# A change to a kernel

A Trainium2 kernel in raw Bass. Each change is traced through the code before it is run; then its result is given, and at the end why.

## The inputs

From the reference program:

~~~python
D_MODEL = 1024
BATCH = 1
SEQ = 1024
DEPTH = 1
CHUNK = 64
HEAD_DIM = 64
A_Q_HEADS = 8
A_KV_HEADS = 2
A_GROUP = A_Q_HEADS // A_KV_HEADS
A_WINDOW = 128
A_BAND = A_WINDOW // CHUNK
B_HEADS = 8
B_LEFT_CHUNKS = 8
B_BAND = B_LEFT_CHUNKS + 1
B_REL_CLIP = 256
T5_BUCKETS = 32
T5_MAX_DIST = 128
D_FF = 4 * D_MODEL
EPS = 1e-6
SCALE = HEAD_DIM ** -0.5
NEG = -1e30
A_Q_W = A_Q_HEADS * HEAD_DIM
A_KV_W = A_KV_HEADS * HEAD_DIM
B_W = B_HEADS * HEAD_DIM
MIX_W = A_Q_W + B_W
IN_W = A_Q_W + 2 * A_KV_W + 3 * B_W
kernel_name = "hybrid_swa_sink_chunked_relbias_block"
_drawn_inputs = setup_inputs
def setup_inputs(seed: int = 0) -> dict:
    key = jax.random.key(seed)
    ks = jax.random.split(key, 14)
    f32 = jnp.float32
    nrm = lambda k, shp, sc: jax.random.normal(k, shp, f32) * sc
    return {
        "x": nrm(ks[0], (BATCH, SEQ, D_MODEL), 1.0),
        "w_in": nrm(ks[1], (DEPTH, D_MODEL, IN_W), D_MODEL ** -0.5),
        "b_in": nrm(ks[2], (DEPTH, IN_W), 0.02),
        "w_out": nrm(ks[3], (DEPTH, MIX_W, D_MODEL), MIX_W ** -0.5),
        "sinks": nrm(ks[4], (DEPTH, A_Q_HEADS), 0.5),
        "t5_bias": nrm(ks[5], (T5_BUCKETS, A_Q_HEADS), 0.2),
        "rel_table": nrm(ks[6], (DEPTH, 2 * B_REL_CLIP + 1, B_HEADS), 0.2),
        "g_pre_mix": 1.0 + nrm(ks[7], (DEPTH, D_MODEL), 0.05),
        "g_post_mix": 1.0 + nrm(ks[8], (DEPTH, D_MODEL), 0.05),
        "g_pre_mlp": 1.0 + nrm(ks[9], (DEPTH, D_MODEL), 0.05),
        "g_post_mlp": 1.0 + nrm(ks[10], (DEPTH, D_MODEL), 0.05),
        "w_up": nrm(ks[11], (DEPTH, D_MODEL, D_FF), D_MODEL ** -0.5),
        "w_down": nrm(ks[12], (DEPTH, D_FF, D_MODEL), D_FF ** -0.5),
    }
def setup_inputs(seed=0):
    import zlib
    import numpy as np
    out = dict(_drawn_inputs(seed))
    spreads = {}
    factors = {'sinks': 8.0}
    for name, (base, spread) in spreads.items():
        noise = np.random.default_rng([zlib.crc32(name.encode()), seed]).standard_normal(out[name].shape)
        drawn = base * np.exp(spread * noise) if base else spread * noise
        out[name] = __import__('jax').numpy.asarray(drawn.astype(out[name].dtype))
    for name, factor in factors.items():
        out[name] = (out[name] * factor).astype(out[name].dtype)
    return out
~~~

## The kernel

This version passes the check below. Parts that the changes do not touch are left out, as marked.

~~~python
import math
from contextlib import ExitStack
import numpy as np
import concourse.bass as bass
from concourse import mybir
P = 128
D = 1024
SEQ = 1024
T = SEQ // P
KT = D // P
HD = 64
FF = 4 * D
# ... lines 13 to 18 left out
NCH = FF // FC
FIRST_TILES = 3
FILL_TILES = 10
VW = 640
VH = VW // 2
A_STEPS = 4 * T
STEPS = 8 * T
V_HALVES = 2 * (T - 2)
# ... lines 27 to 44 stand in the diff
STEPS2 = 7 * NCH
DOWN_LOADS = [(0, c) for c in range(NCH)] + [(k, c) for c in range(NCH) for k in (2, 1)]
LOADED = {kc: n for n, kc in enumerate(DOWN_LOADS)}
RING = 4
A_KEYS, B_KEYS = 2, 5
LA, LB = 384, 768
F32 = mybir.dt.float32
F32R = mybir.dt.float32r
ALU = mybir.AluOpType
ACT = mybir.ActivationFunctionType
def slot_of(t):
# ... lines 56 to 61 stand in the diff
    return {5: 1, 6: 3, 7: 3, 4: 4, 3: 5}[p] + part
def chunk_made(c):
    return max(MADE[c, p] for p in STEADY)
def keys_of(n):
    return min(n % T + 1, A_KEYS if n < A_STEPS else B_KEYS)
# ... lines 67 to 76 left out
def step_of(triple):
    return min(n for n in range(STEPS) if filled(n) > triple)
# ... lines 79 to 88 left out
        return [(0, nk, True), (nk, nk, False)]
    return [(0, 4, True), (4, 4, True), (8, 2, False)]
def chunks_until(n):
    return sum(len(chunks_of(m)) for m in range(n))
def chunk_banks():
# ... lines 94 to 100 stand in the diff
def copied(n, c):
    by_act = chunks_of(n)[c][2]
    return sum(d[2] == by_act for m in range(n) for d in chunks_of(m)) + sum(d[2] == by_act for d in chunks_of(n)[:c + 1])
def copies(n, by_act):
    return sum(c[2] == by_act for m in range(n + 1) for c in chunks_of(m))
CHUNK_BANKS = chunk_banks()
# ... lines 107 to 114 left out
def build(nc, x, w_in, b_in, w_out, sinks, t5, rel, g_pre_mix, g_post_mix, g_pre_mlp, g_post_mlp,
# ... lines 116 to 120 left out
    def sem(name):
        return ctx.enter_context(nc.semaphore(name))
    with ctx:
# ... lines 124 to 169 left out
        mixr_hi = sb("mixr_hi", 144, [P, 2, KT, P], F32R)
        mixr_lo = sb("mixr_lo", 152, [P, 2, KT, P], F32R)
        gy = sb("gy", 200, [P, D])
        raw = unit("raw", 92, [P, 2, KT, P])
        b_raw, b_lo = ({p: unit(f"{n}{p}", u, [P, KH, HALF], dt) for p, u in ((3, 48), (5, 52), (6, 56), (7, 60), (4, 84))}
# ... lines 175 to 182 stand in the diff
        stage = [unit(f"stage{m}", 64 + m, [P, HALF]) for m in range(8)]
        A11, A12, A22, S1, S2, S3, S4, A21 = stage
        p1s = unit("p1s", 102, [P, HALF])
        u2 = unit("u2", 100, [P, HALF])
# ... lines 187 to 337 left out
        s_y = sem("y_ready")
# ... lines 339 to 352 left out
        s_ts = sem("t3_t4_formed")
        s_bhi = sem("group1_hi_parts_ready")
        s_blo = sem("group1_lo_parts_ready")
        s_up = [sem(f"up_landed{n}") for n in range(2)]
# ... lines 357 to 362 stand in the diff
        s_u3 = sem("u3_combined")
        s_u4 = sem("u4_combined")
        s_c = {m: sem(f"c{m}_combined") for m in (11, 12, 21, 22)}
        s_u = {m: sem(f"u{m}_squared") for m in (11, 12, 21, 22)}
# ... lines 367 to 394 left out
        def up_bank(c, p):
            return ps[:, BANKS[MADE[c, p] - 1], :]
# ... lines 397 to 401 left out
        def rstd(dve, chain, done, ss, std, var, ya, rs):
            nc.vector.tensor_scalar(var, ss, 1.0 / D, EPS, ALU.mult, ALU.add).then_inc(chain, 1)
            nc.vector.reciprocal(ya, std).then_inc(chain, 1)
            dve.wait_ge(chain, done + 2)
            nc.vector.tensor_tensor(rs, ya, ya, ALU.mult).then_inc(chain, 1)
            dve.wait_ge(chain, done + 3)
            nc.vector.tensor_tensor(rs, rs, var, ALU.mult).then_inc(chain, 1)
            dve.wait_ge(chain, done + 4)
            nc.vector.tensor_scalar(rs, rs, -0.5, 1.5, ALU.mult, ALU.add).then_inc(chain, 1)
            dve.wait_ge(chain, done + 5)
            nc.vector.tensor_tensor(rs, rs, ya, ALU.mult).then_inc(chain, 1)
# ... lines 413 to 415 left out
        def _(sp):
# ... lines 417 to 510 left out
            sp.dma_start(up_raw[0][:], w_up[0]).then_inc(s_up[0], 16)
            sp.wait_ge(s_pv, STEPS)
# ... lines 513 to 515 left out
            for pos in range(T):
                s, t = pos % 2, ORDER[pos]
                if pos == T - 2:
                    sp.wait_ge(s_mh, T)
                    sp.wait_ge(s_ml, T)
                    sp.dma_start(up_raw[1][:], w_up[1]).then_inc(s_up[1], 16)
# ... lines 522 to 528 left out
            for c in range(NCH):
                if c == NCH - 1:
                    sp.wait_ge(s_prod, chunk_made(c - 1))
# ... lines 532 to 535 left out
                elif c == NCH - 2:
# ... lines 537 to 543 left out
                if c + 2 < NCH:
                    sp.wait_ge(s_wlo[c % 2], weights_at(c, 3))
                    sp.dma_start(up_raw[c % 2][:], w_up[c + 2]).then_inc(s_up[c % 2], 16)
                if c == NCH - 1:
                    sp.wait_ge(s_prod, MADE[c, 2])
                    for r in range(4, 9):
                        sp.dma_start(w11[r][:], w_down[r, :, 0, 0:HALF]).then_inc(s_w11[2 if r < 6 else 3], 16)
                sp.wait_ge(s_u[11], c + 1)
                sp.dma_start(u_dram[0, c], A11[:]).then_inc(s_ust[0], 16)
                sp.wait_ge(s_u[22], c + 1)
                sp.dma_start(u_dram[2, c], A22[:]).then_inc(s_ust[2], 16)
# ... lines 555 to 557 left out
                else:
                    sp.wait_ge(s_u[21], c + 1)
                    sp.dma_start(u_dram[1, c], A12[:]).then_inc(s_ust[1], 16)
# ... lines 561 to 569 left out
            sp.wait_ge(s_prod, len(SEQUENCE))
            loaded = 0
            for n in range(RING, STEPS2):
# ... lines 573 to 581 left out
                if n == RING:
                    sp.wait_ge(s_u[21], NCH)
                    sp.dma_start(u_dram[1, NCH - 1], A12[:]).then_inc(s_ust[1], 16)
# ... lines 585 to 608 left out
        def _(pool):
# ... lines 610 to 615 left out
            for lo, hi, b in t5_runs():
                last = nc.gpsimd.tensor_scalar(arow[:, lo:hi], t5row[:, b:b + 1].to_broadcast([8, hi - lo]),
                                               -1.0, None, ALU.mult)
            last.then_inc(s_rows, 1)
            nc.gpsimd.tensor_scalar(brow[:, 0:384], relrow[:, 0:1].to_broadcast([8, 384]), -1.0, None,
                                    ALU.mult)
            nc.gpsimd.tensor_scalar(brow[:, 384:LB], relrow[:, 1:385], -1.0, None, ALU.mult
                                    ).then_inc(s_rows, 1)
            for p in range(8):
                s = p % 2
                pool.wait_ge(s_bl[s], 32 * (p // 2 + 1))
                if p < 4:
                    nc.gpsimd.memset(bias_a[0:64, s, :, 0:64], -NEG)
                    nc.gpsimd.memset(bias_a[0:64, s, :, 192:256], -NEG)
                    nc.gpsimd.memset(bias_a[64:128, s, :, 0:128], -NEG).then_inc(s_bm, 1)
# ... lines 631 to 653 stand in the diff
                if c >= 1:
                    for m in (3, 4, 5, 6):
                        pool.wait_ge(s_ust[m], 16 * c)
                nc.gpsimd.tensor_tensor(S1[:], A21[:], A22[:], ALU.add).then_inc(s_usum, 1)
                pool.wait_ge(s_usum, 4 * c + 1)
                nc.gpsimd.tensor_tensor(S2[:], S1[:], A11[:], ALU.subtract).then_inc(s_usum, 1)
# ... lines 660 to 670 stand in the diff
            u_sums(NCH - 2)
            u_sums(NCH - 1)
        @block.scalar
        def _(act):
            load_first_weights(act, 0)
            act.wait_ge(s_ch1, 1)
            nc.scalar.activation(spare[:, 2:3], epsc, ACT.Sqrt).then_inc(s_warm, 1)
            def square(k):
# ... lines 679 to 681 left out
                nc.scalar.activation((sq[:, k % 2] if k else sumsq[:].rearrange("p t n -> p (t n)")),
                                     xraw[:, k].rearrange("p t n -> p (t n)"), ACT.Square).then_inc(s_sq, 1)
# ... lines 684 to 690 left out
            for k in range(KT):
# ... lines 692 to 694 left out
                nc.scalar.activation(x_hi[:, k], two(6), ACT.Copy, scale=g1[:, k:k + 1]).then_inc(s_xhi, 1)
                if k:
                    first_hi(k)
                for n in SQUARES[k]:
# ... lines 699 to 705 stand in the diff
                e, h = half_tile(i)
                act.wait_ge(s_et, i + 1)
                if e == 0:
                    act.wait_ge(s_rowst, 32)
                elif e in USERS:
# ... lines 711 to 723 left out
            def copy_chunk(n, c):
# ... lines 725 to 727 left out
                dst, src = chunk_copy(n, c)
                nc.scalar.activation(dst, src, ACT.Copy).then_inc(s_pta, 1)
            def exp(n, hh):
# ... lines 731 to 738 left out
                src, dst = (score_a, prob_a) if n < A_STEPS else (prob_b, prob_b)
                nc.scalar.activation(dst[:, slot, c0:], src[:, slot, c0:], ACT.Exp, bias=nmax[:, slot:slot + 1], scale=-1.0,
# ... lines 741 to 751 left out
            for n in range(STEPS + 3):
                if n >= 6 and n % 4 == 2:
                    store_mix((n - 6) // 4)
                if 1 <= n < LATE:
                    copy_chunk(n - 1, 0)
                if n < STEPS:
                    for hh in range(2):
                        exp(n, hh)
                if 1 <= n <= STEPS:
                    for c in range(0 if n >= LATE else 1, len(chunks_of(n - 1))):
# ... lines 762 to 766 left out
                for j in range(FILL_TILES):
                    if split_step(j) == n:
                        act.wait_ge(s_win[j % 2], 32 + 16 * (j // 2))
                        nc.scalar.activation(wf_hi[j % 2][:], w_raw[j % 2][:], ACT.Copy).then_inc(s_whi0, 1)
# ... lines 771 to 777 stand in the diff
                j = ORDER[pos]
                act.wait_ge(s_t2, pos + 1)
                if j == 0:
                    act.wait_ge(s_ml, 4)
# ... lines 782 to 795 left out
            def transposed(pos):
                if ORDER[pos] < 4:
                    group0_hi(pos)
                else:
                    group1_b22(pos)
            def b_hi_part(p, part):
                cols = (slice(0, 256), slice(256, 512), slice(0, 512))[part]
                tiles = (2, 4, 4)[part]
                if p == 3:
                    act.wait_ge(s_b22, tiles)
                elif p == 5:
                    act.wait_ge(s_tt1, tiles)
                elif p == 6:
                    act.wait_ge(s_ts2, tiles)
                else:
                    act.wait_ge(s_ts, 2 * tiles)
                nc.scalar.activation(b_hi[p][:, :, cols], b_raw[p][:, :, cols], ACT.Copy).then_inc(s_bhi, 1)
            def w_hi(c, ps_):
                s = c % 2
                w = up_raw[s]
                for p in ps_:
                    if p in (1, 2, 4):
# ... lines 818 to 824 stand in the diff
                    nc.scalar.activation(wc_hi[s][p][:], src, ACT.Copy).then_inc(s_whi[s], 1)
            def out_norm(pos, between, before_h):
                s = pos % 2
                act.wait_ge(s_y, pos + 1)
                nc.scalar.activation(two(6), two(2 * s), ACT.Square, accum_out=ss2[:, s:s + 1]).then_inc(s_ssq, 1)
                act.wait_ge(s_ssq, 2 * pos + 1)
                nc.scalar.activation(std2[:, s:s + 1], ss2[:, s:s + 1], ACT.Sqrt, bias=epsc, scale=1.0 / D
                                     ).then_inc(s_std2, 1)
                between()
                act.wait_ge(s_x1, pos + 1)
                nc.scalar.activation(two(6), xr[:, s], ACT.Square, accum_out=ss2[:, 2 + s:3 + s]).then_inc(s_ssq, 1)
                act.wait_ge(s_ssq, 2 * pos + 2)
                nc.scalar.activation(std2[:, 2 + s:3 + s], ss2[:, 2 + s:3 + s], ACT.Sqrt, bias=epsc, scale=1.0 / D
                                     ).then_inc(s_std2, 1)
                before_h()
                act.wait_ge(s_ch2, STEP * (2 * pos + 2))
                nc.scalar.activation(hs[:, s], xr[:, s], ACT.Copy, scale=rs2[:, 2 + s:3 + s]).then_inc(s_h, 1)
            def nothing():
# ... lines 843 to 850 left out
            for pos in range(T - 2):
                out_norm(pos, lambda: next_tiles(pos), nothing)
            def first_weights():
                transposed(T - 3)
                act.wait_ge(s_wofree, 1)
                w_hi(0, (1, 2))
                w_hi(1, (1, 2))
# ... lines 858 to 887 stand in the diff
                    w_hi(c + 1, WEIGHTS)
            def square_group0(t):
                act.wait_ge(s_yev, 13 + t)
                if t:
                    act.wait_ge(s_ssf, t)
                nc.scalar.activation(dump[:], y[:, t], ACT.Square, accum_out=ss1[:, t:t + 1]).then_inc(s_ssf, 1)
# ... lines 894 to 896 left out
            def square_d1(b):
# ... lines 898 to 900 left out
                nc.scalar.activation(dump[:, 0:HALF], y[:, 4 + b, HALF:D], ACT.Square, accum_out=ssb[:, b:b + 1]
                                     ).then_inc(s_ssh, 1)
            def last_root(b):
                act.wait_ge(s_yev, 25 + b)
                act.wait_ge(s_ssf, 4 + b)
                nc.scalar.activation(dump[:, 0:HALF], y[:, 4 + b, 0:HALF], ACT.Square, accum_out=ss1[:, 4 + b:5 + b]
# ... lines 907 to 910 left out
            for n in range(STEPS2):
# ... lines 912 to 919 left out
                elif q < 3:
# ... lines 921 to 925 left out
                if c < 4 and q in (1, 3, 4):
                    act.wait_ge(s_dn, NCH * q)
                    if q == 1:
                        dst = y[:, 4 + c, 0:HALF]
                    elif q == 3:
                        dst = y[:, c, HALF:D]
                    else:
                        act.wait_ge(s_yev, 5 + c)
                        dst = y[:, 4 + c, HALF:D]
                    nc.scalar.activation(dst, down_bank(q - 1, c), ACT.Copy).then_inc(s_ycp, 1)
                if q == 5 and 8 <= c < 12:
                    square_group0(c - 8)
                elif q == 5 and c == 12:
                    root_group0()
                elif q == 6 and 8 <= c < 12:
# ... lines 941 to 945 left out
        def _(dve):
            nc.vector.memset(epsc, EPS).then_inc(s_ch1, 1)
            def value_lo(k):
                dve.wait_ge(s_wvhi, k + 1)
                nc.vector.tensor_tensor(wv_lo[k][:], wv_raw[k][:], wv_hi[k][:].bitcast(F32), ALU.subtract
                                        ).then_inc(s_wvlo, 1)
            def first_lo(k):
                dve.wait_ge(s_w1hi, k + 1)
                nc.vector.tensor_tensor(w1_lo[:, k], w1_raw[:, k], w1_hi[:, k].bitcast(F32), ALU.subtract
                                        ).then_inc(s_w1lo, 1)
            def add_squares(k):
# ... lines 957 to 960 left out
                nc.vector.tensor_tensor(total, total, sq[:, k % 2], ALU.add).then_inc(s_acc, 1)
            dve.wait_ge(s_g1, 16)
            for k in range(KT):
# ... lines 964 to 966 left out
                nc.vector.scalar_tensor_tensor(out=x_lo[:, k], in0=two(6), scalar=g1[:, k:k + 1],
                                               in1=x_hi[:, k].bitcast(F32), op0=ALU.mult, op1=ALU.subtract).then_inc(s_xlo, 1)
                if k:
                    first_lo(k)
# ... lines 971 to 979 stand in the diff
                    dve.wait_ge(s_id, 2)
# ... lines 981 to 988 stand in the diff
            nc.vector.tensor_scalar(sink, sink, -1.0, None, ALU.mult).then_inc(s_sink, 1)
            value_lo(4)
            def tile_scaled(i):
                e, h = half_tile(i)
                if i < 2 * FIRST_TILES:
                    dve.wait_ge(s_first, i + 1)
                    bank = 2 * e + h
                else:
                    dve.wait_ge(s_fill, V_HALVES + i - 2 * FIRST_TILES + 1)
                    bank = 4 + i % 2
                if i >= 2:
                    dve.wait_ge(s_elo, i - 1)
                nc.vector.scalar_tensor_tensor(out=tmp[:, i % 2], in0=ps[:, bank, :], scalar=(1.0 if is_key(e) else -SCALE),
                                               in1=rrow[:, h * 512:h * 512 + 512], op0=ALU.mult, op1=ALU.mult
                                               ).then_inc(s_et, 1)
            def tile_lo(i):
# ... lines 1005 to 1010 left out
                elif e in USERS:
                    dve.wait_ge(s_qk, USERS[e])
                nc.vector.scalar_tensor_tensor(out=lo[:, cols], in0=tmp[:, i % 2], scalar=bias_of(e),
                                               in1=hi[:, cols].bitcast(F32), op0=ALU.add, op1=ALU.subtract).then_inc(s_elo, 1)
            def values(t, b, bank):
                cols = slice(b * VH, b * VH + VH)
                nc.vector.scalar_tensor_tensor(out=v_tok[:, t, cols], in0=ps[:, bank, 0:VH], scalar=rs1[:, t:t + 1],
                                               in1=bv[:, cols], op0=ALU.mult, op1=ALU.add).then_inc(s_vst, 1)
# ... lines 1019 to 1021 left out
            for i in range(2 * FIRST_TILES):
                if i < 3:
                    value_lo(5 + i)
# ... lines 1025 to 1032 left out
            def scores(n):
# ... lines 1034 to 1043 left out
                elif n >= 2 and group_a:
                    dve.wait_ge(s_exp, 2 * (n - 1))
                elif n >= 2:
# ... lines 1047 to 1049 left out
                for hh in range(2):
# ... lines 1051 to 1056 left out
                    nc.vector.tensor_tensor_reduce(
                        (score_a if group_a else prob_b)[:, slot, c0:c1], score_of(n, hh),
                        (bias_a if group_a else bias_b)[:, p % 2, hh, c0:c1], 1.0,
                        sink[:, p + 4 * hh:p + 4 * hh + 1] if group_a else 3.0e38, ALU.add, ALU.min,
                        nmax[:, slot:slot + 1]).then_inc(s_nm, 1)
            def normalize(n, hh):
# ... lines 1063 to 1070 left out
                nc.vector.tensor_scalar(prob_of(n, hh)[:, c0:c1], prob_of(n, hh)[:, c0:c1], rinv[:, at:at + 1],
                                        None, ALU.mult).then_inc(s_p, 1)
            def copy_chunk(n, c):
# ... lines 1074 to 1076 left out
                dst, src = chunk_copy(n, c)
                nc.vector.tensor_copy(dst, src).then_inc(s_ptd, 1)
# ... lines 1079 to 1082 left out
            def wo_low(k):
                dve.wait_ge(s_wohi, k + 1)
                nc.vector.tensor_tensor(wo_lo[:, k], wo_raw[:, k], wo_hi[:, k].bitcast(F32), ALU.subtract).then_inc(s_wolo, 1)
            def mix_lo(pos):
                dve.wait_ge(s_mh, pos + 1)
                nc.vector.tensor_tensor(blocks4(mixr_lo, pos), mix[:, :, slot_of(ORDER[pos])],
                                        blocks4(mixr_hi, pos).bitcast(F32), ALU.subtract).then_inc(s_ml, 1)
            for n in range(STEPS + 1):
# ... lines 1091 to 1097 left out
                if n < STEPS:
                    scores(n)
                if n >= LATE:
                    copies_of(n - 1)
                if n < STEPS:
# ... lines 1103 to 1107 left out
                if 1 <= n < LATE:
                    copies_of(n - 1)
                for j in range(FILL_TILES):
                    if split_step(j) == n:
                        dve.wait_ge(s_whi0, j + 1)
                        nc.vector.tensor_tensor(wf_lo[j % 2][:], w_raw[j % 2][:], wf_hi[j % 2][:].bitcast(F32), ALU.subtract
                                                ).then_inc(s_wlo0, 1)
# ... lines 1115 to 1121 stand in the diff
                cols = slice(j * P, (j + 1) * P)
                if g == 0:
                    dve.wait_ge(s_b1hi, j + 1)
                    nc.vector.tensor_tensor(b1_lo[:, :, cols], raw[:, j % 2], b1_hi[:, :, cols].bitcast(F32), ALU.subtract
                                            ).then_inc(s_b1lo, 1)
                    return
                form_t1(pos)
                form_t2(pos)
                form_t34(pos)
            def form_t1(pos):
# ... lines 1132 to 1134 left out
                for k in range(KH):
                    last = nc.vector.scalar_tensor_tensor(
                        out=b_raw[5][:, k, j * P:(j + 1) * P], in0=turned(pos)[:, k * P:(k + 1) * P], scalar=g2[:, k:k + 1],
                        in1=raw[:, j % 2, k], op0=ALU.mult, op1=ALU.subtract)
                last.then_inc(s_tt1, 1)
            def form_t2(pos):
                j = ORDER[pos] - 4
                cols = slice(j * P, (j + 1) * P)
                dve.wait_ge(s_tt1, j + 1)
                dve.wait_ge(s_b22, j + 1)
                nc.vector.tensor_tensor(b_raw[6][:, :, cols], b_raw[3][:, :, cols], b_raw[5][:, :, cols], ALU.subtract
                                        ).then_inc(s_ts2, 1)
            def form_t34(pos):
# ... lines 1148 to 1150 left out
                nc.vector.tensor_tensor(b_raw[7][:, :, cols], b_raw[6][:, :, cols], raw[:, j % 2, 0:KH], ALU.subtract
                                        ).then_inc(s_ts, 1)
                nc.vector.tensor_tensor(b_raw[4][:, :, cols], b_raw[6][:, :, cols], raw[:, j % 2, KH:KT], ALU.subtract
                                        ).then_inc(s_ts, 1)
            def b_lo_part(p, part):
                cols = (slice(0, 256), slice(256, 512), slice(0, 512))[part]
                dve.wait_ge(s_bhi, parts_made(p, part))
                if p in (3, 5):
                    dve.wait_ge(s_ts2, (2, 4, 4)[part])
                elif p == 6:
                    dve.wait_ge(s_ts, (4, 8, 8)[part])
                nc.vector.tensor_tensor(b_lo[p][:, :, cols], b_raw[p][:, :, cols], b_hi[p][:, :, cols].bitcast(F32),
                                        ALU.subtract).then_inc(s_blo, 1)
            def w_lo(c, ps_):
                s = c % 2
                w = up_raw[s]
                for p in ps_:
# ... lines 1168 to 1174 stand in the diff
                s = pos % 2
                one, two_ = slice(s, s + 1), slice(2 + s, 3 + s)
                if pos >= 2:
                    dve.wait_ge(s_t2, pos - 1)
                dve.wait_ge(s_ssq, 2 * pos + 1)
                nc.vector.tensor_tensor(hs[:, s], two(2 * s), gy[:], ALU.mult).then_inc(s_yn, 1)
                between()
                dve.wait_ge(s_std2, 2 * pos + 1)
                rstd(dve, s_ch2, 2 * STEP * pos, ss2[:, one], std2[:, one], var2[:, one], ya2[:, one], rs2[:, one])
                dve.wait_ge(s_ch2, 2 * STEP * pos + STEP)
                dve.wait_ge(s_yn, pos + 1)
                dve.wait_ge(s_xr[s], 16 * (pos // 2 + 1))
                nc.vector.scalar_tensor_tensor(out=xr[:, s], in0=hs[:, s], scalar=rs2[:, one], in1=xr[:, s],
                                               op0=ALU.mult, op1=ALU.add).then_inc(s_x1, 1)
                before_rstd()
                dve.wait_ge(s_std2, 2 * pos + 2)
                rstd(dve, s_ch2, 2 * STEP * pos + STEP, ss2[:, two_], std2[:, two_], var2[:, two_], ya2[:, two_],
                     rs2[:, two_])
            def nothing():
# ... lines 1194 to 1199 left out
            def next_columns(pos):
                if pos >= 2:
                    transposed(pos - 2)
            for pos in range(T - 1):
# ... lines 1204 to 1229 stand in the diff
                    dve.wait_ge(s_usum, 4 * (c - 1) + {11: 3, 12: 3, 21: 4, 22: 1}[m])
                    if m != 12:
                        dve.wait_ge(s_ust[{11: 0, 21: 1, 22: 2}[m]], 16 * c)
                if m == 11:
                    dve.wait_ge(s_p1s, c + 1)
                    dve.wait_ge(s_prod, MADE[c, 2])
                    nc.vector.tensor_tensor(dst[:], up_bank(c, 2), p1s[:], ALU.add).then_inc(s_c[m], 1)
                elif m == 22:
                    dve.wait_ge(s_u3, c + 1)
                    dve.wait_ge(s_prod, MADE[c, 5])
                    nc.vector.tensor_tensor(dst[:], up_bank(c, 5), u3[:], ALU.add).then_inc(s_c[m], 1)
                elif m == 21:
                    dve.wait_ge(s_u3, c + 1)
                    dve.wait_ge(s_prod, MADE[c, 4])
                    nc.vector.tensor_tensor(dst[:], u3[:], up_bank(c, 4), ALU.subtract).then_inc(s_c[m], 1)
                else:
# ... lines 1246 to 1254 stand in the diff
                if c >= 1:
                    dve.wait_ge(s_u3, c)
                    dve.wait_ge(s_u4, c)
                nc.vector.tensor_tensor(u2[:], up_bank(c, 6), p1s[:], ALU.add).then_inc(s_u2, 1)
            def sum_u3(c):
                dve.wait_ge(s_u2, c + 1)
                dve.wait_ge(s_prod, MADE[c, 7])
                if c >= 1:
                    dve.wait_ge(s_c[22], c)
                    dve.wait_ge(s_c[21], c)
                nc.vector.tensor_tensor(u3[:], up_bank(c, 7), u2[:], ALU.add).then_inc(s_u3, 1)
            def sum_u4(c):
                dve.wait_ge(s_u2, c + 1)
                dve.wait_ge(s_prod, MADE[c, 5])
                if c >= 1:
                    dve.wait_ge(s_usum, 4 * (c - 1) + 3)
                nc.vector.tensor_tensor(A21[:], up_bank(c, 5), u2[:], ALU.add).then_inc(s_u4, 1)
            for s in range(2):
                dve.wait_ge(s_x1st[s], 16 * (T // 2))
# ... lines 1274 to 1292 stand in the diff
            for c in range(2, NCH - 1):
                w_lo(c + 1, (1, 2, 5))
                sum_u2(c)
                w_lo(c + 1, (6,))
                sum_u3(c)
                combine(c, 11)
                w_lo(c + 1, (7,))
                combine(c, 22)
                sum_u4(c)
                w_lo(c + 1, (4, 3))
                combine(c, 21)
                combine(c, 12)
            def add_product(q, b, last=False):
                bank = down_bank(q - 1, b)
                u = y[:, 4 + b, 0:HALF]
                if q == 2:
                    dve.wait_ge(s_ycp, b + 1)
                    nc.vector.tensor_tensor(y[:, b, 0:HALF], bank, u, ALU.add).then_inc(s_yev, 1)
                elif q == 4:
                    dve.wait_ge(s_ycp, 5 + b)
                    nc.vector.tensor_tensor(y[:, b, HALF:D], bank, y[:, b, HALF:D], ALU.add).then_inc(s_yev, 1)
                elif q == 7:
                    nc.vector.tensor_tensor(u, u, bank, ALU.subtract).then_inc(s_yev, 1)
                elif not last:
                    nc.vector.tensor_tensor(u, bank, u, ALU.add).then_inc(s_yev, 1)
                elif q == 5:
                    dve.wait_ge(s_yev, 9 + b)
                    nc.vector.tensor_tensor(y[:, b, HALF:D], u, y[:, b, HALF:D], ALU.add).then_inc(s_yev, 1)
                else:
                    dve.wait_ge(s_yev, 17 + b)
                    dve.wait_ge(s_ycp, 9 + b)
                    nc.vector.tensor_tensor(y[:, 4 + b, HALF:D], u, y[:, 4 + b, HALF:D], ALU.add).then_inc(s_yev, 1)
            def next_weights(q, c):
                if q == 2:
                    i = LOADED[1, c]
                    dve.wait_ge(s_wl[i % RING], 16 * (i // RING + 1))
                    nc.vector.tensor_tensor(w12[c][:], w12[c][:], w11[c][:], ALU.subtract).then_inc(s_tsum, 1)
                elif q == 3:
                    nc.vector.tensor_tensor(w12[c][:], w22[c][:], w12[c][:], ALU.subtract).then_inc(s_tsum, 1)
                elif q == 4:
                    nc.vector.tensor_tensor(w11[c][:], w12[c][:], w11[c][:], ALU.subtract).then_inc(s_tsum, 1)
                elif q == 5:
                    nc.vector.tensor_tensor(w21[c][:], w12[c][:], w21[c][:], ALU.subtract).then_inc(s_tsum, 1)
            def low_parts(n):
                q, c, r = n // NCH, n % NCH, ring_slot(n)
                dve.wait_ge(s_shi, n + 1)
                nc.vector.tensor_tensor(sm_lo[r][:], sm_raw[r][:], sm_hi[r][:].bitcast(F32), ALU.subtract).then_inc(s_slo, 1)
                dve.wait_ge(s_thi, n + 1)
                nc.vector.tensor_tensor(tm_lo[r][:], down_weights[q][c][:], tm_hi[r][:].bitcast(F32), ALU.subtract
                                        ).then_inc(s_tlo, 1)
            def normalise(b):
                cols = slice(4 + b, 5 + b)
                dve.wait_ge(s_ssf, 5 + b)
                nc.vector.tensor_tensor(y[:, 4 + b, 0:HALF], y[:, 4 + b, 0:HALF], gf[:, 0:HALF], ALU.mult).then_inc(s_yg, 1)
# ... lines 1347 to 1349 left out
                nc.vector.scalar_tensor_tensor(out=var, in0=ss, scalar=1.0 / D, in1=vb[:, b:b + 1], op0=ALU.mult, op1=ALU.add
# ... lines 1351 to 1353 left out
                nc.vector.tensor_tensor(rs, ya, ya, ALU.mult).then_inc(s_chf, 1)
                dve.wait_ge(s_chf, done + 3)
                nc.vector.tensor_tensor(rs, rs, var, ALU.mult).then_inc(s_chf, 1)
                dve.wait_ge(s_chf, done + 4)
                nc.vector.tensor_scalar(rs, rs, -0.5, 1.5, ALU.mult, ALU.add).then_inc(s_chf, 1)
                dve.wait_ge(s_chf, done + 5)
                nc.vector.tensor_tensor(rs, rs, ya, ALU.mult).then_inc(s_chf, 1)
# ... lines 1361 to 1363 left out
                nc.vector.scalar_tensor_tensor(out=xf[4 + b][:], in0=y[:, 4 + b], scalar=rs, in1=xf[4 + b][:],
                                               op0=ALU.mult, op1=ALU.add).then_inc(s_olast, 1)
# ... lines 1366 to 1368 left out
            sum_u3(NCH - 1)
# ... lines 1370 to 1376 left out
            for n in range(4, STEPS2):
# ... lines 1378 to 1382 left out
                elif 4 <= c < 8 and q in (5, 6):
# ... lines 1384 to 1388 left out
                if 0 <= half < 8:
# ... lines 1390 to 1393 left out
                    nc.vector.tensor_tensor(y[:, half // 2, cols], y[:, half // 2, cols], gf[:, cols], ALU.mult
# ... lines 1395 to 1399 left out
                elif q == 6 and 8 <= c < 12:
# ... lines 1401 to 1403 left out
                    nc.vector.scalar_tensor_tensor(out=xf[t][:], in0=y[:, t], scalar=rs1[:, t:t + 1], in1=xf[t][:],
                                                   op0=ALU.mult, op1=ALU.add).then_inc(s_o, 1)
                elif q == 6 and c >= 12:
                    b = c - 12
                    dve.wait_ge(s_ssh, b + 1)
                    nc.vector.tensor_tensor(y[:, 4 + b, HALF:D], y[:, 4 + b, HALF:D], gf[:, HALF:D], ALU.mult
                                            ).then_inc(s_ygh, 1)
            dve.wait_ge(s_ssh, 4)
            nc.vector.tensor_scalar(vb, ssb, 1.0 / D, EPS, ALU.mult, ALU.add).then_inc(s_vb, 1)
# ... lines 1413 to 1420 left out
        def _(pe):
# ... lines 1422 to 1441 left out
            def value_products(t, b, bank, k):
                tok = slice(t * P, (t + 1) * P)
                cols = slice(b * VH, b * VH + VH)
                return three(ps[:, bank, 0:VH], x_hi[:, k, tok], x_lo[:, k, tok], wv_hi[k][:, cols], wv_lo[k][:, cols],
# ... lines 1446 to 1490 left out
            def scores(n):
# ... lines 1492 to 1498 left out
                elif n >= 2:
# ... lines 1500 to 1512 left out
            def transposes(n, c):
                start, count, by_act = chunks_of(n)[c]
                nk = keys_of(n)
                bank, former = CHUNK_BANKS[n, c]
# ... lines 1517 to 1519 left out
                elif former is None:
# ... lines 1521 to 1524 left out
                for i in range(count):
                    hh, k = (start + i) // nk, (start + i) % nk
                    last = pe.transpose(ps[:, bank, i * P:(i + 1) * P], prob_of(n, hh)[:, c0 + k * P:c0 + (k + 1) * P], ident[:])
# ... lines 1528 to 1553 left out
            for n in range(STEPS + 1):
                first, end = min(filled(n - 1), 8 * HALVES), filled(min(n, STEPS - 1))
                if n < STEPS:
                    scores(n)
                if 2 <= n < LATE:
# ... lines 1559 to 1570 left out
                if n >= LATE:
                    weigh(n - 2)
            pe.wait_ge(s_nm, 2 * STEPS)
            pe.wait_ge(s_ml, 1)
            out_steps(range(2))
            weigh(STEPS - 1)
            out_steps(range(2, KT)).then_inc(s_y, 1)
            def out_tile(pos, low_first=False, between=None):
# ... lines 1579 to 1603 left out
                last.then_inc(s_y, 1)
# ... lines 1605 to 1623 left out
            def product(c, p):
# ... lines 1625 to 1627 left out
                if FORMER[at] is not None:
                    done, by = SEQUENCE[FORMER[at]]
                    if by == 1:
                        pe.wait_ge(s_p1s, done + 1)
                    elif by == 2:
                        pe.wait_ge(s_c[11], done + 1)
                    elif by == 6:
                        pe.wait_ge(s_u2, done + 1)
                    elif by == 7:
                        pe.wait_ge(s_u3, done + 1)
                    elif by == 5:
                        pe.wait_ge(s_c[22], done + 1)
                        pe.wait_ge(s_u4, done + 1)
                    elif by == 4:
                        pe.wait_ge(s_c[21], done + 1)
                    else:
                        pe.wait_ge(s_c[12], done + 1)
# ... lines 1645 to 1650 left out
                last.then_inc(s_prod, 1)
# ... lines 1652 to 1662 left out
            for c, p in SEQUENCE[4:]:
                if c == 0:
                    pe.wait_ge(s_blo, parts_made(p, 1 if p in (5, 6) else 2))
# ... lines 1666 to 1676 left out
            for n in range(STEPS2 - RING):
# ... lines 1678 to 1680 left out
                if n == 0:
                    pe.wait_ge(s_c[12], NCH - 1)
                    pe.wait_ge(s_p1s, NCH)
                    pe.wait_ge(s_c[11], NCH)
                    pe.wait_ge(s_u2, NCH)
                elif n == NCH:
                    for m in (21, 22, 12):
                        pe.wait_ge(s_c[m], NCH)
                elif c == 0 and q in (3, 5, 6):
# ... lines 1690 to 1735 left out
~~~

## The check

Each version is built for the chip and then run in the instruction-level simulator with its race detector on. The run must end, and the outputs must be finite and agree with the reference within bounds. A version can fail by a data race, a semaphore race, a deadlock, NaN or inf, wrong values, a read of memory that it has not written, or a refusal by the build. The simulator fills memory that was never written with NaN and refuses most reads of bytes that still belong to an earlier tile.

## Change 1, to the kernel above

~~~diff
--- before.py
+++ after.py
@@ -27,18 +27,19 @@
 HALVES = V_HALVES + 2 * FILL_TILES
 LATE = 54
 USERS = {4: T, 7: 4 * T, 8: 4 * T, 9: 5 * T, 10: 5 * T, 11: 6 * T, 12: 6 * T}
-SQUARES = ((0,), (1,), (2, 3), (4,), (5, 6), (7,), (), ())
+SQUARES = ((0,), (1, 2), (3, 4), (5, 6), (7,), (), (), ())
 WO_STEPS = (59, 61, 63, 64, 64, 64, 64, 64)
 HALF = SEQ // 2
 KH = KT // 2
 ORDER = (0, 4, 1, 5, 2, 3, 6, 7)
 STEADY = (1, 2, 6, 7, 5, 4, 3)
-SEQUENCE = [(0, 1), (0, 2), (1, 1), (1, 2), (0, 5), (1, 5), (0, 6), (0, 7), (0, 4), (0, 3), (1, 6), (1, 7), (1, 4), (1, 3)
+SEQUENCE = [(0, 1), (0, 2), (1, 1), (1, 2), (0, 5), (1, 5), (0, 6), (1, 6), (0, 7), (1, 7), (0, 4), (0, 3), (1, 4), (1, 3)
             ] + [(c, p) for c in range(2, NCH) for p in STEADY]
 MADE = {cp: n + 1 for n, cp in enumerate(SEQUENCE)}
-BANKS = [0, 1, 2, 3, 4, 5, 6, 7, 0, 1, 2, 6, 7, 4] + [(0, 1, 3, 5, 2, 6, 7, 4)[n % 8] for n in range(7 * (NCH - 2))]
+BANKS = [0, 1, 2, 3, 4, 5, 6, 7, 0, 1, 6, 0, 4, 2] + [(6, 0, 7, 1, 3, 5, 4, 2)[n % 8] for n in range(7 * (NCH - 2))]
 FORMER = [max((m for m in range(n) if BANKS[m] == BANKS[n]), default=None) for n in range(len(BANKS))]
 WEIGHTS = (1, 2, 5, 6, 7, 4, 3)
+SUMS = ((1, 5), (1, 6), (0, 5), (0, 6), (0, 7), (0, 3), (1, 7), (1, 3))
 DOWN = (1, 2, 3, 5, 6, 7, 4)
 DOWN_BANKS = ([BANKS[n] for n in range(-8, -4)], [BANKS[n] for n in range(-4, 0)])
 STORED = {1: 0, 2: 1, 4: 2, 5: 3, 6: 4, 7: 5, 3: 6}
@@ -56,6 +57,8 @@
     return 2 * (t % 4) + t // 4
 def weights_at(c, p):
     return 7 * (c // 2) + WEIGHTS.index(p) + 1
+def sum_at(c, p):
+    return SUMS.index((c, p)) + 1 if c < 2 else 4 * c + (5, 6, 7, 3).index(p) + 1
 def ring_slot(n):
     return n % RING + (RING if n >= STEPS2 - RING else 0)
 def parts_made(p, part):
@@ -94,7 +97,7 @@
     banks, last = {}, {}
     for n in range(STEPS):
         for c in range(len(chunks_of(n))):
-            bank = (6, 4, 5)[len(banks) % 3] if n >= LATE else 6
+            bank = (6, 4, 5)[len(banks) % 3] if n >= LATE - 1 else 6
             banks[n, c] = bank, last.get(bank)
             last[bank] = n, c
     return banks
@@ -175,8 +178,8 @@
                        for n, dt in (("b_raw", F32), ("b_lo", F32R)))
         b_hi = {p: unit(f"b_hi{p}", u, [P, KH, HALF], F32R) for p, u in ((3, 88), (5, 0), (6, 4), (7, 8), (4, 92))}
         up_raw = [unit("up_raw0", 80, [P, KT, FC]), unit("up_raw1", 96, [P, KT, FC])]
-        wc_units = ({1: (16, 17), 2: (18, 19), 4: (20, 21), 5: (22, 23), 6: (24, 25), 7: (26, 27), 3: (12, 13)},
-                    {1: (30, 31), 2: (28, 29), 4: (14, 15), 5: (72, 73), 6: (74, 75), 7: (76, 77), 3: (78, 79)})
+        wc_units = ({1: (16, 17), 2: (18, 19), 4: (12, 13), 5: (22, 23), 6: (24, 25), 7: (26, 27), 3: (20, 21)},
+                    {1: (30, 31), 2: (28, 29), 4: (14, 15), 5: (74, 75), 6: (78, 79), 7: (72, 73), 3: (76, 77)})
         wc_hi = [{p: unit(f"wc_hi{s}_{p}", u[0], [P, KH, P], F32R) for p, u in wc_units[s].items()} for s in range(2)]
         wc_lo = [{p: unit(f"wc_lo{s}_{p}", u[1], [P, KH, P], F32R) for p, u in wc_units[s].items()} for s in range(2)]
         wc_raw = [{p: unit(f"wc_raw{s}_{p}", wc_units[s][p][1], [P, KH, P]) for p in (5, 6, 7, 3)} for s in range(2)]
@@ -357,6 +360,7 @@
         s_wsum = sem("up_weight_sums_ready")
         s_whi = [sem(f"up_hi_ready{n}") for n in range(2)]
         s_wlo = [sem(f"up_lo_ready{n}") for n in range(2)]
+        s_relu = sem("first_chunk_relu_ready")
         s_prod = sem("up_products_made")
         s_p1s = sem("p1_copied")
         s_u2 = sem("u2_combined")
@@ -631,23 +635,26 @@
                 else:
                     nc.gpsimd.memset(bias_b[0:64, s, :, 576:640], -NEG)
                     nc.gpsimd.memset(bias_b[64:128, s, :, 0:64], -NEG).then_inc(s_bm, 1)
-            def weight_sums(c):
+            def weight_sum(c, p):
                 s = c % 2
                 w = up_raw[s]
                 a11, a12, a21, a22 = w[:, 0:KH, 0:P], w[:, KH:KT, 0:P], w[:, 0:KH, P:FC], w[:, KH:KT, P:FC]
-                pool.wait_ge(s_up[s], 16 * (c // 2 + 1))
-                if c >= 2:
-                    pool.wait_ge(s_prod, chunk_made(c - 2))
-                nc.gpsimd.tensor_tensor(wc_raw[s][5][:], a21, a22, ALU.add).then_inc(s_wsum, 1)
-                if c == 1:
-                    pool.wait_ge(s_blo, 2)
-                pool.wait_ge(s_wsum, 4 * c + 1)
-                nc.gpsimd.tensor_tensor(wc_raw[s][6][:], wc_raw[s][5][:], a11, ALU.subtract).then_inc(s_wsum, 1)
-                nc.gpsimd.tensor_tensor(wc_raw[s][7][:], a11, a21, ALU.subtract).then_inc(s_wsum, 1)
-                if c == 0:
-                    pool.wait_ge(s_y, T)
-                pool.wait_ge(s_wsum, 4 * c + 2)
-                nc.gpsimd.tensor_tensor(wc_raw[s][3][:], a12, wc_raw[s][6][:], ALU.subtract).then_inc(s_wsum, 1)
+                if p == 5:
+                    pool.wait_ge(s_up[s], 16 * (c // 2 + 1))
+                    if c >= 2:
+                        pool.wait_ge(s_prod, chunk_made(c - 2))
+                    nc.gpsimd.tensor_tensor(wc_raw[s][5][:], a21, a22, ALU.add).then_inc(s_wsum, 1)
+                elif p == 6:
+                    pool.wait_ge(s_wsum, sum_at(c, 5))
+                    nc.gpsimd.tensor_tensor(wc_raw[s][6][:], wc_raw[s][5][:], a11, ALU.subtract).then_inc(s_wsum, 1)
+                elif p == 7:
+                    nc.gpsimd.tensor_tensor(wc_raw[s][7][:], a11, a21, ALU.subtract).then_inc(s_wsum, 1)
+                else:
+                    pool.wait_ge(s_wsum, sum_at(c, 6))
+                    nc.gpsimd.tensor_tensor(wc_raw[s][3][:], a12, wc_raw[s][6][:], ALU.subtract).then_inc(s_wsum, 1)
+            def weight_sums(c):
+                for p in (5, 6, 7, 3):
+                    weight_sum(c, p)
             def u_sums(c):
                 for m in (11, 22, 21, 12):
                     pool.wait_ge(s_u[m], c + 1)
@@ -660,11 +667,17 @@
                 nc.gpsimd.tensor_tensor(S3[:], A11[:], A21[:], ALU.subtract).then_inc(s_usum, 1)
                 pool.wait_ge(s_usum, 4 * c + 2)
                 nc.gpsimd.tensor_tensor(S4[:], A12[:], S2[:], ALU.subtract).then_inc(s_usum, 1)
+            pool.wait_ge(s_y, T - 1)
+            weight_sum(1, 5)
+            weight_sum(1, 6)
             pool.wait_ge(s_wofree, 1)
             weight_sums(0)
-            weight_sums(1)
+            pool.wait_ge(s_y, T)
+            pool.wait_ge(s_blo, 2)
+            weight_sum(1, 7)
+            weight_sum(1, 3)
+            weight_sums(2)
             u_sums(0)
-            weight_sums(2)
             for c in range(3, NCH):
                 weight_sums(c)
                 u_sums(c - 2)
@@ -699,7 +712,7 @@
                     square(n)
                 if k >= 4:
                     value_hi(k - 4)
-                if k == KT - 2:
+                if k == KT - 3:
                     act.wait_ge(s_ss1, 1)
                     nc.scalar.activation(std1, ss1, ACT.Sqrt, bias=epsc, scale=1.0 / D).then_inc(s_std1, 1)
             def tile_hi(i):
@@ -771,7 +784,7 @@
                 for k in range(KT):
                     if WO_STEPS[k] == n:
                         wo_high(k)
-                if n == STEPS - 1:
+                if n == STEPS - 2:
                     act.wait_ge(s_mix, 15)
                     mix_hi(0)
             def group0_hi(pos):
@@ -818,7 +831,7 @@
                         act.wait_ge(s_up[s], 16 * (c // 2 + 1))
                         src = {1: w[:, 0:KH, 0:P], 2: w[:, KH:KT, 0:P], 4: w[:, KH:KT, P:FC]}[p]
                     else:
-                        act.wait_ge(s_wsum, 4 * c + {5: 1, 6: 2, 7: 3, 3: 4}[p])
+                        act.wait_ge(s_wsum, sum_at(c, p))
                         src = wc_raw[s][p][:]
                     if c >= 2 and p == 1:
                         act.wait_ge(s_prod, chunk_made(c - 2))
@@ -858,30 +871,47 @@
             def last_before_h():
                 transposed(T - 2)
             out_norm(T - 2, lambda: next_tiles(T - 2), first_weights)
-            out_norm(T - 1, nothing, last_before_h)
-            b_hi_part(5, 0)
-            w_hi(0, (5,))
-            transposed(T - 1)
-            b_hi_part(5, 1)
-            w_hi(1, (5,))
-            b_hi_part(6, 0)
-            b_hi_part(6, 1)
-            w_hi(0, (6,))
-            b_hi_part(7, 2)
-            w_hi(0, (7, 4))
-            b_hi_part(4, 2)
-            b_hi_part(3, 2)
-            w_hi(0, (3,))
             def copy_p1(c):
                 act.wait_ge(s_prod, MADE[c, 1])
                 if c >= 1:
                     act.wait_ge(s_c[11], c)
                     act.wait_ge(s_u2, c)
                 nc.scalar.activation(p1s[:], up_bank(c, 1), ACT.Copy).then_inc(s_p1s, 1)
-            copy_p1(0)
-            w_hi(1, (6, 7, 4, 3))
+            def weights_ahead():
+                w_hi(0, (5,))
+                w_hi(1, (5,))
+                copy_p1(0)
+                w_hi(0, (6,))
+            def square_first(n):
+                m = (11, 22, 21, 12)[n]
+                dst = {11: A11, 12: A21, 21: A12, 22: A22}[m]
+                act.wait_ge(s_c[m], 1)
+                nc.scalar.activation(dst[:], dst[:], ACT.Relu).then_inc(s_relu, 1)
+                act.wait_ge(s_relu, n + 1)
+                nc.scalar.activation(dst[:], dst[:], ACT.Square).then_inc(s_u[m], 1)
+            out_norm(T - 1, weights_ahead, last_before_h)
+            b_hi_part(5, 0)
+            transposed(T - 1)
+            b_hi_part(5, 1)
+            b_hi_part(6, 0)
+            w_hi(1, (6,))
+            b_hi_part(6, 1)
+            b_hi_part(7, 2)
+            w_hi(0, (7,))
+            w_hi(1, (7,))
+            b_hi_part(4, 2)
+            w_hi(0, (4,))
+            w_hi(1, (4,))
+            b_hi_part(3, 2)
+            w_hi(0, (3,))
+            w_hi(1, (3,))
+            square_first(0)
             copy_p1(1)
-            w_hi(2, WEIGHTS)
+            square_first(1)
+            w_hi(2, (1, 2))
+            square_first(2)
+            square_first(3)
+            w_hi(2, (5, 6, 7, 4, 3))
             for c in range(2, NCH):
                 copy_p1(c)
                 if c + 1 < NCH:
@@ -971,9 +1001,10 @@
                 if k >= 2:
                     for n in SQUARES[k - 1]:
                         add_squares(n)
-                if k == KT - 2:
+                if k == KT - 3:
                     dve.wait_ge(s_acc, KT - 1)
                     nc.vector.tensor_reduce(out=ss1, in_=sumsq[:], axis=mybir.AxisListType.X, op=ALU.add).then_inc(s_ss1, 1)
+                elif k == KT - 2:
                     dve.wait_ge(s_std1, 1)
                     rstd(dve, s_ch1, 1, ss1, std1, var1, ya1, rs1)
                     dve.wait_ge(s_ch1, 1 + STEP)
@@ -981,8 +1012,9 @@
                     for t in range(T):
                         last = nc.vector.tensor_scalar(diag[:, t * P:(t + 1) * P], ident[:], rs1[:, t:t + 1], None, ALU.mult)
                     last.then_inc(s_diag, 1)
-                elif k >= 4:
-                    value_lo(min(k - 4, 2))
+                elif k == KT - 1:
+                    for n in range(3):
+                        value_lo(n)
             value_lo(3)
             dve.wait_ge(s_const, 144)
             nc.vector.tensor_scalar(bcol[:, 1:9], bcol[:, 1:9], -SCALE, None, ALU.mult).then_inc(s_bsc, 1)
@@ -1115,7 +1147,7 @@
                 for k in range(KT):
                     if WO_STEPS[k] == n:
                         wo_low(k)
-                if n == STEPS - 1:
+                if n == STEPS - 2:
                     mix_lo(0)
             def transposed(pos):
                 g, j = group(pos)
@@ -1168,7 +1200,7 @@
                     src = {1: w[:, 0:KH, 0:P], 2: w[:, KH:KT, 0:P], 4: w[:, KH:KT, P:FC]}[p] if p in (1, 2, 4) else wc_raw[s][p][:]
                     dve.wait_ge(s_whi[s], weights_at(c, p))
                     if p in (5, 6):
-                        dve.wait_ge(s_wsum, 4 * c + {5: 2, 6: 4}[p])
+                        dve.wait_ge(s_wsum, sum_at(c, {5: 6, 6: 3}[p]))
                     nc.vector.tensor_tensor(wc_lo[s][p][:], src, wc_hi[s][p][:].bitcast(F32), ALU.subtract
                                             ).then_inc(s_wlo[s], 1)
             def out_norm(pos, between, before_rstd):
@@ -1204,26 +1236,23 @@
                 out_norm(pos, lambda: next_mix(pos), lambda: next_columns(pos))
             transposed(T - 3)
             w_lo(0, (1, 2))
-            w_lo(1, (1,))
-            out_norm(T - 1, nothing, lambda: w_lo(1, (2,)))
+            out_norm(T - 1, nothing, lambda: w_lo(1, (1, 2)))
             form_t1(T - 2)
             form_t2(T - 2)
+            w_lo(0, (5,))
             form_t1(T - 1)
             b_lo_part(5, 0)
-            w_lo(0, (5,))
-            form_t2(T - 1)
             b_lo_part(5, 1)
             w_lo(1, (5,))
+            form_t2(T - 1)
             b_lo_part(6, 0)
             form_t34(T - 2)
             form_t34(T - 1)
             b_lo_part(6, 1)
             w_lo(0, (6,))
+            w_lo(1, (6,))
             b_lo_part(7, 2)
-            w_lo(0, (7, 4))
-            b_lo_part(4, 2)
-            b_lo_part(3, 2)
-            w_lo(0, (3,))
+            w_lo(0, (7,))
             def combine(c, m):
                 dst = {11: A11, 12: A21, 21: A12, 22: A22}[m]
                 if c >= 1:
@@ -1246,9 +1275,10 @@
                     dve.wait_ge(s_u4, c + 1)
                     dve.wait_ge(s_prod, MADE[c, 3])
                     nc.vector.tensor_tensor(dst[:], up_bank(c, 3), dst[:], ALU.add).then_inc(s_c[m], 1)
-                dve.wait_ge(s_c[m], c + 1)
-                nc.vector.scalar_tensor_tensor(out=dst[:], in0=dst[:], scalar=0.0, in1=dst[:], op0=ALU.max, op1=ALU.mult
-                                               ).then_inc(s_u[m], 1)
+                if c >= 1:
+                    dve.wait_ge(s_c[m], c + 1)
+                    nc.vector.scalar_tensor_tensor(out=dst[:], in0=dst[:], scalar=0.0, in1=dst[:], op0=ALU.max, op1=ALU.mult
+                                                   ).then_inc(s_u[m], 1)
             def sum_u2(c):
                 dve.wait_ge(s_p1s, c + 1)
                 dve.wait_ge(s_prod, MADE[c, 6])
@@ -1274,19 +1304,25 @@
             dve.wait_ge(s_t2, T)
             combine(0, 11)
             sum_u2(0)
+            w_lo(1, (7,))
+            b_lo_part(4, 2)
+            w_lo(0, (4,))
+            sum_u3(0)
+            b_lo_part(3, 2)
+            w_lo(0, (3,))
             sum_u4(0)
-            sum_u3(0)
             combine(0, 22)
-            w_lo(1, (6, 7, 4, 3))
+            w_lo(1, (4, 3))
             combine(0, 21)
             combine(0, 12)
             w_lo(2, (1, 2))
             sum_u2(1)
             sum_u3(1)
+            w_lo(2, (5, 6))
             combine(1, 11)
             combine(1, 22)
             sum_u4(1)
-            w_lo(2, (5, 6, 7))
+            w_lo(2, (7,))
             combine(1, 21)
             combine(1, 12)
             w_lo(2, (4, 3))
~~~

### Trace

1. The hunks in diff order.
- Constants: `SQUARES`, `SEQUENCE`, `BANKS`; new `SUMS` and `sum_at`; `chunk_banks` threshold `LATE - 1`.
- `wc_units`: units of weights 4 and 3 (slot 0) and of 5, 6, 7, 3 (slot 1). New semaphore `s_relu`.
- Pool: `weight_sum(c, p)` replaces the body of `weight_sums`. (1,5) and (1,6) come first behind `s_y >= T - 1`, and `weight_sums(2)` precedes `u_sums(0)`.
- ACT: std1 root one k earlier, `mix_hi(0)` at `STEPS - 2`, `sum_at` waits, new tail order, `square_first` for chunk 0.
- DVE: `ss1` reduction and rstd split over k = 5 and 6, `value_lo` moved to k = 7, `mix_lo(0)` at `STEPS - 2`, `w_lo` waits, tail reordered, squaring in `combine` only for c >= 1.

2. Do the product numbers and banks agree? `MADE` becomes (0,1)1, (0,2)2, (1,1)3, (1,2)4, (0,5)5, (1,5)6, (0,6)7, (1,6)8, (0,7)9, (1,7)10, (0,4)11, (0,3)12, (1,4)13, (1,3)14.
Former users: (0,7) in bank 0 follows (0,1), wait `s_p1s >= 1`. (1,7) in bank 1 follows (0,2), wait `s_c[11] >= 1`. (0,4) in bank 6 follows (0,6), wait `s_u2 >= 1`. (0,3) in bank 0 follows (0,7), wait `s_u3 >= 1`. (1,4) in bank 4 follows (0,5), waits `s_c[22]` and `s_u4`. (1,3) in bank 2 follows (1,1), wait `s_p1s >= 2`.
In steady state each product follows the one eight earlier, for example (2,6) in bank 7 after (1,6), wait `s_u2 >= 2`. Each bank is read before it is overwritten.

3. Does `sum_at` match Pool's order? Pool issues (1,5), (1,6), (0,5), (0,6), (0,7), (0,3), (1,7), (1,3), which is `SUMS`, values 1 to 8. For c = 2, `sum_at(2, 5)` is 9, the next increment. The low part of weight 5 overwrites `wc_raw[s][5]`, which sum 6 reads; `sum_at(c, {5: 6, 6: 3}[p])` waits for that reader. Closed.

4. Do `w_hi` and `w_lo` keep `WEIGHTS` order per slot? ACT slot 0: 1, 2, 5, 6, 7, 4, 3. ACT slot 1: 1, 2, 5, 6, 7, 4, 3. DVE gives the same sequence for each slot, and chunk 2 is (1,2), (5,6), (7), (4,3). `weights_at` counts hold.

5. Are the early sums (1,5) and (1,6) safe in memory? Pool writes units 75 and 79 behind `pool.wait_ge(s_y, T - 1)`. Units look like 2 KiB each (`raw` takes 92 to 95 for 8 KiB), so 75 would be 150 to 152 KiB, in the second half of `mixr_hi` (144 to 152), and 79 the second half of `mixr_lo`.
`s_y >= 7` means positions 0 to 6 are done. If position 7 uses `mixr` slot 1, PE may still be reading there. `blocks4` and `out_tile` are left out, so the slot is not shown and this stays a possible race only.

6. `wc_hi[0][4]` now sits in unit 12 and is written by ACT in the tail after `out_norm(T - 1, ...)`, whose first line is `act.wait_ge(s_y, pos + 1)` with value 8. The old Pool write of unit 13 waited for the same count. `wc_raw[0][3]` moves to unit 21, behind `s_wofree`, like weights 5 to 7. Closed.

7. Does chunk 0's squaring on ACT disturb `s_u`? `square_first` waits `s_c[m] >= 1`, writes relu, waits `s_relu >= n + 1`, then squares with `then_inc(s_u[m], 1)`. DVE's first increment of `s_u[m]` comes in `combine(1, m)`, after a wait on `s_usum`; Pool's first `s_usum` increment needs every `s_u[m] >= 1`. The increments are ordered. `sum_u4(1)` overwrites A21 only after `s_usum >= 3`. Closed.

8. ACT's `copy_p1(0)` now stands in `between` of the last `out_norm` and needs `s_prod >= 1` before ACT produces the last `hs`. PE's lines for its first four products (1652 to 1662) are left out, so whether product (0,1) precedes the last transposes is not shown.

9. The DVE tail after `out_norm(T - 1, ...)` becomes:
`form_t1(6)`, `form_t2(6)`, `w_lo(0, (5,))`, `form_t1(7)`, `b_lo_part(5, 0)`, `b_lo_part(5, 1)`, `w_lo(1, (5,))`, `form_t2(7)`, `b_lo_part(6, 0)`.
What does `b_lo_part(5, 1)` wait for? First `dve.wait_ge(s_bhi, parts_made(5, 1))`, which is 2. ACT's `b_hi_part(5, 1)` waits `s_tt1 >= 4`; `form_t1(7)` precedes, so this can be met.
Then `if p in (3, 5): dve.wait_ge(s_ts2, (2, 4, 4)[part])`, and with part 1 the value is 4.

10. Who makes `s_ts2` reach 4? The increment is the `.then_inc(s_ts2, 1)` in `form_t2`, once per call. `ORDER = (0, 4, 1, 5, 2, 3, 6, 7)` has group 1 tiles at positions 1, 3, 6 and 7, so j = 0, 1, 2, 3.
Positions 1 and 3 run earlier through `transposed`, giving 2. `form_t2(T - 2)` gives 3. The fourth is `form_t2(T - 1)`.
Before the change `form_t2(T - 1)` stood ahead of `b_lo_part(5, 1)`. Now it stands behind it, on the same engine.

11. Could the wait let later instructions past? It blocks DVE's own stream. The Trainium skill's ScalarE/VectorE queue statement is strict FIFO, so the increment behind the wait cannot run first. `b_lo_part(5, 0)` needs only `s_ts2 >= 2` and passes.
The wait has a purpose: `b_lo[5]` and `b_raw[5]` share unit 52, and `form_t2` reads `b_raw[5]`. No other printed line increments `s_ts2`; `b_hi_part(6, ...)` on ACT only waits on it.
DVE therefore stops at `s_ts2 = 3` against 4 on every schedule.

12. What follows? ACT passes `b_hi_part(5, 1)` and `b_hi_part(6, 0)` may pass on 2, but `b_hi_part(6, 1)` needs `s_ts2 >= 4` and stops. PE lacks low part 5 and stops at (0,5). No engine outside DVE can release it.

13. Remaining places. The std1 change keeps order: `ss1` at k = 5, ACT root at `KT - 3`, `s_std1` wait at k = 6. The adding of squares up to `s_acc >= KT - 1` by k = 5 fits `SQUARES` ending at k = 4. `value_lo(0..2)` moves to k = 7 and keeps its order. `mix_hi(0)` at `STEPS - 2` still waits `s_mix >= 15`; who makes that count is left out.

14. Weighing. The self-wait of DVE on `s_ts2 >= 4` is certain from printed lines. The `mixr` overlap of step 5 would be met somewhat earlier if the hidden slot choice is position parity, but it rests on unseen lines. The forecast is a deadlock: `b_lo_part(5, 1)` waits for `form_t2(T - 1)`, which is queued after it.

Verdict before the run: it deadlocks (chance of passing: 3 in 100).

### Result

The version deadlocked.

~~~text
DeadlockException: Deadlock detected!
simulate(): machine quiescent with 20 timeline(s) still parked — deadlock:
  core 0 I-10443: parked on SemWait { wait: SyncWait { sync_type: semaphore, id: 195, ant_name: Some("group1_lo_parts_ready"), wait_mode: sem_ge_imm, wait_value: Some(2), wait_reg: None }, receive_overhead_ns: 12 }
  core 0 I-1282: parked on SemWait { wait: SyncWait { sync_type: semaphore, id: 195, ant_name: Some("group1_lo_parts_ready"), wait_mode: sem_ge_imm, wait_value: Some(2), wait_reg: None }, receive_overhead_ns: 35 }
  core 0 I-2699: parked on SemWait { wait: SyncWait { sync_type: semaphore, id: 192, ant_name: Some("t2_formed"), wait_mode: sem_ge_imm, wait_value: Some(4), wait_reg: None }, receive_overhead_ns: 8 }
[cut]
~~~

## Trying a fix

Steps 9 to 11 name the fault. `t2_formed` (likely `s_ts2`) parks at 4, held by `b_lo_part(5, 1)`; both `group1_lo_parts_ready` waits for 2 lack its increment. The list is cut. The repair must issue `form_t2(T - 1)` before that wait.

~~~diff
--- before.py
+++ after.py
@@ -1243,7 +1243,7 @@
             form_t1(T - 1)
             b_lo_part(5, 0)
+            form_t2(T - 1)
             b_lo_part(5, 1)
             w_lo(1, (5,))
-            form_t2(T - 1)
             b_lo_part(6, 0)
             form_t34(T - 2)
~~~

`form_t2(T - 1)` needs `s_tt1` and `s_b22` at 4, which the preceding `form_t1(T - 1)` and ACT's `transposed(T - 1)` supply. `s_ts2` then reaches 4 before `b_lo_part(5, 1)` overwrites `b_raw[5]`. The later product, bank and weight waits close when followed forward. No count or space changes. What remains is the possible overlap of the early sums in units 75 and 79 with `mixr`, which rests on left-out lines and could show as a race. Chance of passing: 77 in 100.

The patched version passed the check.

The run confirms the deadlock's cause and the patch, though not on a chip. This is a cure: the wait on `s_ts2` stays, and its fourth increment now precedes it. Only the order in which DVE issues these calls is given up; the rest of the change stays. The overlap that the forecast left open rested on left-out lines. The race detector accepted the early sums, but no run tested that hunk alone.

## Why change 1 failed

The deciding rule is that an increment behind a wait in one engine's stream cannot satisfy that wait. Before the change, `form_t2(T - 1)` stood ahead of `b_lo_part(5, 1)`, so the wait could be met and still kept `b_lo[5]` from overwriting `b_raw[5]` before `form_t2` read it. A chip would hang too (not run); the Trainium skill's page on debugging hangs names unsatisfiable semaphore waits as a usual cause.

The trace in hindsight. The forecast of a deadlock was right. Steps 9 to 11 decided it.

Step 2 states a rule that holds throughout only from (2,3), product 20 counted from 0, and gives an example outside it: "each product follows the one eight earlier, for example (2,6) in bank 7 after (1,6)". Counting from 0, (2,6) is product 16 and (1,6) is 7, nine earlier; (2,1), product 14 in bank 6, follows (0,4), product 10, four earlier. The named former user and its `s_u2` wait are right.

Steps 5 and 8 rested on left-out lines. The patched version keeps the early Pool sums and `copy_p1(0)` in `between`, and it passed, so the race detector accepted both and neither blocks the run; the chip's behaviour there is not run.

To carry over. When calls are reordered within one engine's stream, check every wait there on a semaphore that the stream itself raises, whether the wait or the increment moved. The increments still ahead of the wait, together with those that other engines can make without it, must reach its count.
